# A change to a kernel

A Trainium2 kernel in raw Bass. Each change is traced through the code before it is run; then its result is given, and at the end why.

## The inputs

From the reference program:

~~~python
D_MODEL = 1024
BATCH = 1
SEQ = 256
DEPTH = 1
GLA_HEADS = 4
GLA_DK = 64
GLA_DV = 128
GLA_GATE_RANK = 16
GLA_GATE_TEMP = 16.0
GLA_CHUNK = 64
SWA_HEADS = 8
SWA_KV_HEADS = 2
SWA_HEAD_DIM = 64
SWA_WINDOW = 128
SWA_BLOCK = 128
PEER_HEADS = 8
PEER_N_KEYS = 128
PEER_N_EXPERTS = PEER_N_KEYS * PEER_N_KEYS
PEER_QUERY_DIM = 256
PEER_TOPK = 16
PEER_TOKEN_BLOCK = 128
RMS_EPS = 1e-6
GLA_QK_WIDTH = GLA_HEADS * GLA_DK
GLA_WIDTH = GLA_HEADS * GLA_DV
SWA_WIDTH = SWA_HEADS * SWA_HEAD_DIM
SWA_KV_WIDTH = SWA_KV_HEADS * SWA_HEAD_DIM
MIX_WIDTH = GLA_WIDTH + SWA_WIDTH
IN_WIDTH = 2 * GLA_QK_WIDTH + GLA_WIDTH + GLA_GATE_RANK + GLA_WIDTH + SWA_WIDTH + 2 * SWA_KV_WIDTH
DEPTH_2 = 2
N_HEADS = 8
HEAD_DIM = D_MODEL // N_HEADS
Q_LORA = 256
KV_LORA = 128
IDX_HEADS = 8
IDX_DIM = 64
IDX_TOPK_MAX = 256
N_KV_GROUPS = 2
HEADS_PER_GROUP = N_HEADS // N_KV_GROUPS
CMP_LEN = 32
CMP_STRIDE = 16
CMP_HID = 256
SLC_BLK = 64
N_SLC_MAX = 16
WIN = 512
D_FF = 4 * D_MODEL
Q_BLK = 128
def setup_inputs(seed=0):
    out = dict(first_inputs(seed))
    for name, value in second_inputs(seed + 1).items():
        if name != "x":
            out[name + "_2"] = value
    return out
def setup_inputs(seed=0):
    import zlib
    import numpy as np
    out = dict(_drawn_inputs(seed))
    spreads = {}
    factors = {'norm2_g': 3.291,
     'b_gla_alpha': 2.944,
     'gla_norm_g': 3.818,
     'swa_norm_g': 3.269,
     'g_attn_2': 2.708,
     'g_mlp_2': 15.709,
     'a_g_q_lat_2': 3.11,
     'a_g_kv_lat_2': 8.0,
     'a_g_k_idx_2': 3.164,
     'g_kv_shared_2': 200.0,
     'cmp_pos_k_2': 28.37,
     'g_final_2': 175.449,
     'cmp_pos_v_2': 64.0}
    for name, (base, spread) in spreads.items():
        noise = np.random.default_rng([zlib.crc32(name.encode()), seed]).standard_normal(out[name].shape)
        drawn = base * np.exp(spread * noise) if base else spread * noise
        out[name] = __import__('jax').numpy.asarray(drawn.astype(out[name].dtype))
    for name, factor in factors.items():
        out[name] = (out[name] * factor).astype(out[name].dtype)
    return out
~~~

## The kernel

This version passes the check below. Parts that the changes do not touch are left out, as marked.

~~~python
from contextlib import ExitStack
import concourse.bass as bass
from concourse import mybir
ALU = mybir.AluOpType
ACT = mybir.ActivationFunctionType
F32 = mybir.dt.float32
BF16 = mybir.dt.bfloat16
F32R = mybir.dt.float32r
U32 = mybir.dt.uint32
I32 = mybir.dt.int32
AX = mybir.AxisListType.X
P = 128
T = 256
TT = T // P
D = 1024
C = D // P
# ... lines 17 to 19 left out
GH, GK, GV, CHUNK, SUB = 4, 64, 128, 64, 16
# ... lines 21 to 24 left out
SH, SD = 8, 64
PH, NKEY, TOPK = 8, 128, 16
NH, HD = 8, 128
IH, IDIM, ITOP = 8, 64, 64
QL = 256
NB = 32
CL, CS, NCMP = 32, 16, 15
HID = 256
FF = 4096
BROW = 384
# ... lines 35 to 42 left out
MOD = 6 * C
ARING = 4
# ... lines 45 to 65 left out
BODY = 8
_COLS = [("b_ada", 48), ("n1", 8), ("n2", 8), ("b_alpha", 2), ("gla_g", 4), ("swa_g", 4), ("fin", 8),
         ("attn", 16), ("mlp", 16), ("q_lat", 2), ("kv_lat", 1), ("k_idx", 1), ("kv_sh", 8), ("fin2", 8),
         ("pos_k", 32), ("pos_v", 32)]
COL, _n = {}, 0
for _name, _k in _COLS:
    COL[_name] = _n
    _n += _k
NCOL = _n
NORMS = ["n1", "gla", "swa", "n2", "fin", "attn0", "lat", "mlp0", "attn1", "mlp1", "fin2"]
NORM = {n: i + 1 for i, n in enumerate(NORMS)}
def attention_units():
    units = [("swa", tt, j + 4 * half, 0, True, True) for tt in range(TT) for j in range(4) for half in range(2)]
    units += [("dsa", tt, h, 0, True, True) for tt in range(TT) for h in range(NH)]
    units += [("nsa", tt, h, b, b == 0, b == 1) for tt in range(TT) for h in range(NH) for b in range(2)]
    return units
UNITS = attention_units()
SPAN = {k: (min(i for i, u in enumerate(UNITS) if u[0] == k), 1 + max(i for i, u in enumerate(UNITS) if u[0] == k))
        for k in ("swa", "dsa", "nsa")}
# ... lines 85 to 91 stand in the diff
peer_read split_hi split_lo split_lo_pool x_hi x_split slice_hi slice_lo act_f32 act_hi gate_logits gates_exp lists_ready
lists_psum lists_copied ones_set onehots products combined weighted acc_done x_ready widx_psum
widx_copied rel_psum rel_relu rel_added causal_done relb_spread row_psum row_copied row_stored bias_loaded
bias_ready q_copied qabs_copied ckv_psum ckv_copied act_tiles hs_ready windows_ready hid_gelu hid_psum
hid_copied hid_spread kc_copied vc_ready gate_psum gate_exp cmp_psum cmp_shifted cmp_exp cmp_ready cmp_t
cmp_t_copied out_ready out_stored""".split()
def build(nc, xT_d, c_d, cols_d, ada_d, weights_d, small_d, alpha_d, keys_d, relb_d, onehot_d, sinks_d, out_d):
    ctx = ExitStack()
    with ctx:
# ... lines 101 to 112 left out
        s = {n: ctx.enter_context(nc.semaphore(n)) for n in SEMS}
        slot_full = [ctx.enter_context(nc.semaphore(f"slot_full{k}")) for k in range(RING)]
        ada_full = [ctx.enter_context(nc.semaphore(f"ada_full{k}")) for k in range(ARING)]
        ring = sb("ring", [P, RING, D])
        ring_lo = sb("ring_lo", [P, RING, D], F32R, where["ring"])
        ring_hi = sb("ring_hi", [P, 2, D], F32R)
        big = sb("big", [P, NKEY, T])
        XT = sb("XT", [P, C, T])
        Xh, Xl = sb("Xh", [P, C, T], F32R), sb("Xl", [P, C, T], F32R)
        scr = sb("scr", [P, 2 * D])
        sq = sb("sq", [P, C, T])
        R = sb("R", [P, 3 * T])
# ... lines 125 to 129 left out
        cols = sb("cols", [P, NCOL])
        mod = sb("mod", [P, 48])
        gain = sb("gain", [P, 2 * C])
        eps = sb("eps", [P, 1])
        stats = sb("stats", [P, 16])
        sinks = sb("sinks", [P, SH])
# ... lines 136 to 158 left out
        HTf = area("front", C, T)
        keysT = area("front", 2 * P)
        brow = area("front", NH, BROW)
        early = brow.rearrange("p a b -> p (a b)")
        Rg, Psw = early[:, 0:D], early[:, D:D + 4 * 288].rearrange("p (a b) -> p a b", b=288)
        aring = area("front", ARING, D)
        cs = area("front", D)
        walr = area("front", C, 16)
        walpha = area("front", 256)
# ... lines 168 to 189 left out
        relb = area("front", 8)
        oneh = area("front", BROW)
        relb_all = area("front", NH, P)
# ... lines 193 to 196 left out
        qi, qa = area("back", 4, T), area("back", NH, T)
# ... lines 198 to 202 left out
        KV = area("back", 12, T)
# ... lines 204 to 207 left out
        hx = area("back", 2, NH, 16)
        kc = area("back", 2 * NCMP)
        vcz = area("back", NH, P)
        gates = area("back", TT, 24)
        cmask, cbias = area("back", TT, 16), area("back", TT, 16)
        blk = area("back", NH)
        cS, cP = area("back", TT * NH, 16), area("back", TT * NH, 16)
        cst = area("back", 4, TT * NH)
# ... lines 216 to 220 left out
        pacc = ctx.enter_context(nc.psum_tensor("pacc", [P, C, T], F32))
        paccf = pacc[:, :, :].rearrange("p a b -> p (a b)")
        pu = ctx.enter_context(nc.psum_tensor("pu", [P, 2, 512], F32))
        pm = ctx.enter_context(nc.psum_tensor("pm", [P, 512], F32))
        pn = ctx.enter_context(nc.psum_tensor("pn", [P, 512], F32))
        iota_ps = paccf[:, 3 * 512:3 * 512 + P]
        row_dram = nc.dram_tensor("bias_row", (NH, P, BROW), F32, kind="Internal").ap()
        def slot(n):
            return ring[:, n % RING, :]
        def column(name, i=0):
            return cols[:, COL[name] + i:COL[name] + i + 1]
        def strided(view, dims):
            a = view.ap
            return bass.AP(tensor=view.tensor, offset=view.offset, ap=[list(a[0])] + [list(d) for d in dims])
        def spread(keys):
            a = keys.ap
# ... lines 237 to 242 stand in the diff
            return (paccf[:, 0:T], paccf[:, 1024:1024 + T])[k % 2] if k < GATED_FROM + GROUPS else (pm, pn)[k % 2][:, 0:T]
        def turned_psum(u):
            return paccf[:, (512, 1536)[u % 2]:(512, 1536)[u % 2] + T]
        def out_psum(w, rows):
            return paccf[rows, (1024, 0)[w % 2]:(1024, 0)[w % 2] + P]
# ... lines 248 to 251 left out
        halves = (slice(0, 512), slice(512, D))
        def split_high(act, name, k, g=None):
            n = SLOT[name] + k
            act.wait_ge(slot_full[n % RING], tick(g, BODY // RING * 16, 16 * (n // RING + 1)))
            act.wait_ge(s["slots_used"], tick(g, BODY, n - 1))
            for half in halves:
                nc.scalar.activation(ring_hi[:, n % 2, half], ring[:, n % RING, half], ACT.Copy).then_inc(s["split_hi"], 1)
        def split_low(eng, api, name, k, g=None):
            n = SLOT[name] + k
            for j, half in enumerate(halves):
                eng.wait_ge(s["split_hi"], tick(g, 2 * BODY, 2 * (SPLIT[name] + k) + j + 1))
                api.tensor_tensor(ring_lo[:, n % RING, half], ring[:, n % RING, half],
                                  ring_hi[:, n % 2, half], ALU.subtract).then_inc(s[LOW[name][0]], 1)
# ... lines 265 to 271 stand in the diff
                    sp.wait_ge(s["slots_used"], g * RING + (k + 1 - RING))
                    sp.dma_start(ring[:, k, :], weights_d[bass.ds(g * RING + k, 1), :, :].rearrange("a p n -> (a p) n"))\
                        .then_inc(slot_full[k], 16)
            sp.wait_ge(s["out_ready"], 1)
            sp.dma_start(out_d, sq[:, :, :].rearrange("p a b -> p (a b)")).then_inc(s["out_stored"], 16)
            sp.wait_ge(s["out_stored"], 16)
        @block.gpsimd
        def _(pool):
            n = [0]
            def step(ins):
                n[0] += 1
                ins.then_inc(s["chain_pool"], 1)
# ... lines 284 to 289 stand in the diff
                                         pattern=[[-1, P]], channel_multiplier=1))
            for half in range(2):
                m = mask64[half * 64:half * 64 + 64, :]
                step(nc.gpsimd.affine_select(out=m, in_=m, compare_op=ALU.is_ge, fill=0.0, base=0, pattern=[[1, CHUNK]],
                                             channel_multiplier=-1))
            step(nc.gpsimd.iota(iota_p, pattern=[[1, P]], base=0, channel_multiplier=0))
            step(nc.gpsimd.iota(iota_i, pattern=[[1, T]], base=-P, channel_multiplier=-1))
            step(nc.gpsimd.tensor_copy(iota[:, :], iota_p))
            step(nc.gpsimd.tensor_copy(ndist, iota_i))
            step(nc.gpsimd.affine_select(out=ndist, in_=ndist, compare_op=ALU.is_ge, fill=NEG, base=P,
# ... lines 300 to 306 stand in the diff
                        .then_inc(ada_full[k], 16)
            pool.wait_ge(s["x_split"], 2 * XSPLIT["w_out"] + 2)
            nc.gpsimd.memset(big[:, GATED_FROM:NKEY, :], 1.0).then_inc(s["ones_set"], 1)
            pool.wait_ge(s["slots_used"], SLOT["peer_q"])
            for i in range(2 * PH):
                split_low(pool, nc.gpsimd, "peer_q", i)
            with pool.Fori(0, NKEY // BODY) as g:
# ... lines 314 to 316 left out
            pool.wait_ge(s["row_stored"], 16)
            for h in range(NH):
                src = bass.AP(tensor=row_dram.tensor, offset=h * P * BROW + P - 1, ap=[[BROW - 1, P], [1, T]])
                pool.dma_start(Bt[:, h, :], src).then_inc(s["bias_loaded"], 16)
            pool.dma_start(small, small_d[:, :, 16:48]).then_inc(s["bias_loaded"], 16)
# ... lines 322 to 325 left out
            step(nc.gpsimd.affine_select(out=blk, in_=blk, compare_op=ALU.is_ge, fill=0.0, base=0,
                                         pattern=[[-16, NH]], channel_multiplier=1))
            step(nc.gpsimd.affine_select(out=blk, in_=blk, compare_op=ALU.is_ge, fill=0.0, base=15,
                                         pattern=[[16, NH]], channel_multiplier=-1))
            pool.wait_ge(s["bias_loaded"], 16 * (NH + 1))
            nc.gpsimd.affine_select(out=Bt, in_=Bt, compare_op=ALU.is_ge, fill=NEG, base=P,
                                    pattern=[[0, NH], [-1, T]], channel_multiplier=1).then_inc(s["bias_ready"], 1)
            pool.wait_ge(s["bias_ready"], 1)
            for tt in range(TT):
                n_key = (tt + 1) * P
                pool.wait_ge(s["rel_added"], NH * (tt + 1))
# ... lines 337 to 342 left out
        def _(pe):
            mm = nc.tensor.matmul
            def wait_slot(n):
                pe.wait_ge(slot_full[n % RING], 16 * (n // RING + 1))
            def project(n, e, rhs):
                wait_slot(n)
                if e >= 2:
                    pe.wait_ge(s["evacs"], e - 1)
# ... lines 351 to 353 left out
                last.then_inc(s["slots_used"], 1)
            def project_tokens(n, e, lhs):
                wait_slot(n)
                pe.wait_ge(s["evacs"], e - 1)
# ... lines 358 to 361 left out
                last.then_inc(s["slots_used"], 1)
            def norm_sum(k, chunks=C):
                pe.wait_ge(s["squares"], k)
                for c in range(chunks):
                    last = mm(pn[:, 0:T], ones[:, :], sq[:, c, :], start=(c == 0), stop=(c == chunks - 1))
                last.then_inc(s["sums"], 1)
            def split_ready(name, k, half, g):
                sem, before = LOW[name]
                pe.wait_ge(s[sem], tick(g, 2 * BODY, 2 * (before + k) + half + 1))
# ... lines 371 to 374 left out
            def up_slot(name, k, e, g, per_round, x=None):
                n = SLOT[name] + k
                pe.wait_ge(s["evacs"], tick(g, per_round, e - 1))
# ... lines 378 to 383 left out
                last.then_inc(s["slots_used"], 1)
            def down_slot(name, k, xh, xl, g):
# ... lines 386 to 390 left out
                last.then_inc(s["slots_used"], 1)
            def attend(kind, query, keys, values, extra=None):
                u0, u1 = SPAN[kind]
                def scores(u):
                    if u >= 4:
                        pe.wait_ge(s["att_biased"], u - 3)
                    mm(score_psum(u)[:, 0:keys_of(u)], query(u), keys(u), start=True, stop=True)\
# ... lines 398 to 407 left out
                def products(u):
# ... lines 409 to 418 left out
                    for k, (v, p) in enumerate(pairs):
                        last = mm(out, v, p, start=(k == 0 and UNITS[u][4]), stop=(k == len(pairs) - 1 and UNITS[u][5]))
                    last.then_inc(s["att_pv"], 1)
                for step in range(u0, u1 + 3):
                    if step < u1:
                        scores(step)
                    if u0 <= step - 2 < u1:
# ... lines 426 to 442 stand in the diff
                project(SLOT["w_in"] + i, USE["w_in"] + i, HTf)
                if i == 0:
                    pe.wait_ge(s["alr_copied"], 1)
                    for hp in range(HP):
                        last = mm(pn[:, hp * T:(hp + 1) * T], walpha[0:16, hp * P:(hp + 1) * P], alr[0:16, :],
                                  start=True, stop=True)
                    last.then_inc(s["z_psum"], 1)
            for i in range(13, 18):
                project_tokens(SLOT["w_in"] + i, USE["w_in"] + i, HTf)
            pe.wait_ge(s["gla_ops"], 1)
            pe.wait_ge(s["consts_made"], 1)
            def keys_at(h):
                return slice((h % 2) * 64, (h % 2) * 64 + 64)
            for h in range(GH):
                for c in range(NCHUNK):
                    for i in range(NSUB):
# ... lines 459 to 461 left out
                        last = mm((pm, pn)[h % 2][rows, col:col + SUB],
# ... lines 463 to 465 left out
            for hp in range(HP):
                for tt in range(TT):
                    last = nc.tensor.transpose(paccf[:, 512 + (hp * TT + tt) * P:512 + (hp * TT + tt + 1) * P],
# ... lines 469 to 471 left out
            for c in range(3):
                for h in range(GH):
                    rows = slice((c % 2) * 64, (c % 2) * 64 + 64)
                    base = 1024 + (c % 2) * 512 + (c // 2) * 256 + (h // 2) * GV
                    last = mm(paccf[keys_at(h), base:base + GV], klT[rows, h // 2, c // 2, keys_at(h)],
# ... lines 477 to 479 left out
            for h in range(GH):
                for c in range(NCHUNK):
                    rows = slice((c % 2) * 64, (c % 2) * 64 + 64)
                    base = (h * 2 + c // 2) * CHUNK
                    last = mm((pm, pn)[c % 2][:, base:base + CHUNK], vg[rows, c // 2, h, :],
# ... lines 485 to 496 left out
            mm(pn[:, :], ones[:, :], sq[:, 2:4, :], start=True, stop=True).then_inc(s["sums"], 1)
            pe.wait_ge(s["roots"], NORM["gla"])
# ... lines 499 to 510 left out
            pe.wait_ge(s["normed"], NORM["swa"])
# ... lines 512 to 514 left out
            pe.wait_ge(s["normed"], NORM["n2"])
            def key_scores(i):
                pe.wait_ge(s["evacs"], USE["peer_q"] + i + 1)
# ... lines 518 to 571 left out
            pe.wait_ge(s["normed"], NORM["attn0"])
            for i in range(4):
                project(SLOT["a_in"] + i, USE["a_in"] + i, HTb)
            pe.wait_ge(s["bias_loaded"], 16 * (NH + 1))
# ... lines 576 to 584 left out
            mm(pm[:, :], ones[:, :], sq[:, 2:4, :], start=True, stop=True).then_inc(s["sums"], 1)
            pe.wait_ge(s["normed"], NORM["lat"])
            for i in range(2):
# ... lines 588 to 593 left out
                last.then_inc(s["slots_used"], 1)
            n, e = SLOT["q_idx"], USE["q_idx"]
            wait_slot(n)
            pe.wait_ge(s["evacs"], e)
# ... lines 598 to 601 left out
            last.then_inc(s["slots_used"], 1)
# ... lines 603 to 610 left out
            last.then_inc(s["slots_used"], 1)
            pe.wait_ge(s["evacs"], e + 2)
# ... lines 613 to 629 left out
            last.then_inc(s["slots_used"], 1)
            for i in range(C):
                up_slot("a_o", i, USE["a_o"] + i, None, 0, "a_o" if i == 0 else None)
            def mlp(name):
                norm_sum(NORM[name])
                pe.wait_ge(s["normed"], NORM[name])
# ... lines 636 to 653 left out
            for kv in range(2):
                for i in range(8):
# ... lines 656 to 660 left out
                    last.then_inc(s["slots_used"], 1)
# ... lines 662 to 677 left out
            last.then_inc(s["slots_used"], 1)
# ... lines 679 to 686 left out
            pe.wait_ge(s["evacs"], USE["b_o"])
# ... lines 688 to 713 left out
        def _(act):
            n = [0]
            def step(ins):
                n[0] += 1
                ins.then_inc(s["chain_act"], 1)
                act.wait_ge(s["chain_act"], n[0])
            def f(out, in_, func, **k):
                return nc.scalar.activation(out, in_, func, **k)
            def squares(src, dst):
                f(dst, src, ACT.Square).then_inc(s["squares"], 1)
            def root(k, width=D):
                act.wait_ge(s["sums"], k)
                f(R[:, 0:T], pn[:, 0:T], ACT.Sqrt, scale=1.0 / width, bias=eps[:, 0:1]).then_inc(s["roots"], 1)
            def x_high(x, j):
                f(Xh[:, 4 * j:4 * j + 4, :], x, ACT.Copy).then_inc(s["x_hi"], 1)
# ... lines 729 to 731 left out
            def evac(n_slot, dst, src, **k):
                act.wait_ge(s["slots_used"], n_slot + 1)
                f(dst, src, k.pop("func", ACT.Copy), **k).then_inc(s["evacs"], 1)
            def attend(kind, out_of):
                u0, u1 = SPAN[kind]
                Sx, Px, PTx = (Ssw, Psw, PTsw) if kind == "swa" else (Sb, Pb, PTb)
                def exps(u):
# ... lines 739 to 742 left out
                    f(Px[:, u % 4, 0:wid], Sx[:, u % 4, 0:wid], ACT.Exp, bias=stats[:, u % 4:u % 4 + 1],
                      accum_out=stats[:, 4 + u % 4:5 + u % 4]).then_inc(s["att_exp"], 1)
                def copies(u):
# ... lines 746 to 748 left out
                    f(PTx[:, u % 2, 0:keys_of(u)], turned_psum(u)[:, 0:keys_of(u)],
                      ACT.Copy).then_inc(s["att_copied"], 1)
                def outs(u):
                    if UNITS[u][5]:
                        rows, dst = out_of(u)
                        w = OUTNO[u]
                        act.wait_ge(s["att_pv"], u + 1)
                        f(dst, out_psum(w, rows), ACT.Copy)\
                            .then_inc(s["att_out"], 1)
                for st in range(u0, u1 + 4):
                    if st < u1:
                        exps(st)
                    if u0 <= st - 2 < u1:
# ... lines 762 to 787 stand in the diff
            for i in range(18):
                e = USE["w_in"] + i
                src = entry(e)
                n_slot = SLOT["w_in"] + i
                if i < 2:
                    evac(n_slot, qg[:, i, :], src, scale=float(GK) ** -0.5)
                elif i < 4:
                    evac(n_slot, kg[:, i - 2, :], src)
                elif i < 8:
                    evac(n_slot, rs[:, i - 4, :], src, func=ACT.Silu)
                elif i < 12:
                    evac(n_slot, qs[:, i - 8, :], src, scale=float(SD) ** -0.5)
                elif i == 12:
                    evac(n_slot, ks, src)
                elif i < 17:
                    evac(n_slot, vg[:, :, i - 13, :], src.rearrange("p (a b) -> p a b", a=TT))
                else:
                    evac(n_slot, vs, src.rearrange("p (a b) -> p a b", a=TT))
            act.wait_ge(s["ex_ready"], 1)
            inv = 1.0 / GATE_TEMP
            f(zb, B, ACT.Exp, scale=inv)
            f(eqp, eqp, ACT.Exp, scale=inv)
            f(ebl, ebl, ACT.Exp, scale=inv)
            f(eb, strided(B[:, 0, CHUNK - 1:CHUNK], [[CHUNK, HP * NCHUNK]]), ACT.Exp, scale=inv)
            f(kp, kp, ACT.Exp, scale=inv).then_inc(s["ex_done"], 1)
            act.wait_ge(s["kl_psum"], 1)
            f(klT, paccf[:, 512:1024].rearrange("p (a b c) -> p a b c", a=HP, b=TT), ACT.Copy).then_inc(s["kl_copied"], 1)
            act.wait_ge(s["intra_psum"], 1)
            for par in range(2):
                dst = og.rearrange("p h (a b t) -> p h a b t", a=2, b=2)[:, :, :, par, :]
                last = f(dst, (pm, pn)[par][:, :].rearrange("p (h a t) -> p h a t", h=GH, a=2), ACT.Copy)
# ... lines 819 to 822 left out
            act.wait_ge(s["row_stored"], 16)
            f(Rg[:, 0:512], pm[:, :], ACT.Sqrt, scale=1.0 / GV, bias=eps[:, 0:1])
            f(Rg[:, 512:1024], pn[:, :], ACT.Sqrt, scale=1.0 / GV, bias=eps[:, 0:1]).then_inc(s["roots"], 1)
# ... lines 826 to 836 left out
            act.wait_ge(s["normed"], NORM["swa"])
# ... lines 838 to 845 left out
            act.wait_ge(s["normed"], NORM["n2"])
# ... lines 847 to 863 left out
            act.wait_ge(s["row_stored"], 16)
            def expert_tile(k, g=None):
                act.wait_ge(s["slots_used"], tick(g, BODY, SLOT["peer_u"] + k + 1))
                dst = big[:, k, :] if g is None else big[:, bass.ds(g * BODY + k, 1), :]
                f(dst, entry(USE["peer_u"] + k), ACT.Gelu).then_inc(s["evacs"], 1)
            def gated_tile(k, place, g=None):
                act.wait_ge(s["slots_used"], tick(g, BODY, SLOT["peer_u"] + k + 1))
                act.wait_ge(s["weighted"], tick(g, BODY, k - GATED_FROM + 1))
                f(place, entry(USE["peer_u"] + k), ACT.Gelu).then_inc(s["evacs"], 1)
            def value_slice(k, g=None):
                src = big[:, k, :] if g is None else big[:, bass.ds(g * BODY + k, 1), :]
                f(vh[:, k % 2, :], src, ACT.Copy).then_inc(s["slice_hi"], 1)
# ... lines 876 to 917 left out
            act.wait_ge(s["evacs"], USE["a_in"] + 4)
# ... lines 919 to 922 left out
            f(wi, pm[:, 0:TT * IH].rearrange("p (a b) -> p a b", a=TT), ACT.Copy,
              scale=float(IH) ** -0.5 * float(IDIM) ** -0.5).then_inc(s["widx_copied"], 1)
            act.wait_ge(s["sums"], NORM["lat"])
            f(R[:, 0:T], pn[:, 0:T], ACT.Sqrt, scale=1.0 / QL, bias=eps[:, 0:1])
            f(R[:, T:3 * T], pm[:, :], ACT.Sqrt, scale=1.0 / P, bias=eps[:, 0:1]).then_inc(s["roots"], 1)
            for i in range(2):
                act.wait_ge(s["slots_used"], SLOT["uq"] + i + 1)
                last = f(qT[:, 4 * i:4 * i + 4, :], pacc[:, 4 * i:4 * i + 4, :], ACT.Copy)
            last.then_inc(s["q_copied"], 1)
            act.wait_ge(s["slots_used"], SLOT["q_idx"] + 1)
            for j in range(2):
                f(qi[:, 2 * j:2 * j + 2, :], pu[:, (USE["q_idx"] + j) % 2, :].rearrange("p (a b) -> p a b", a=2), ACT.Copy)\
                    .then_inc(s["evacs"], 1)
            act.wait_ge(s["ckv_psum"], 1)
            f(ckvT, pn[:, 0:T].rearrange("p (a b) -> p a b", a=TT), ACT.Copy).then_inc(s["ckv_copied"], 1)
            act.wait_ge(s["slots_used"], SLOT["uk"] + 1)
            f(qa, pacc[:, :, :], ACT.Copy, scale=float(HD) ** -0.5).then_inc(s["qabs_copied"], 1)
# ... lines 940 to 947 left out
            act.wait_ge(s["slots_used"], SLOT["uv"] + 1)
# ... lines 949 to 951 left out
            def mlp(name, x_no, tiles):
# ... lines 953 to 955 left out
                act.wait_ge(s["normed"], NORM[name])
                both_high(HTb)
                def hidden_tile(k, g=None):
                    j, done = k % 4, (k // BODY) * 4 + k % 4
                    act.wait_ge(s["slots_used"], tick(g, BODY, SLOT[name] + k + 1))
                    f(relu_t[:, j, :], entry(USE[name] + j), ACT.Relu).then_inc(s["evacs"], 1)
                    act.wait_ge(s["evacs"], tick(g, 4, USE[name] + done + 1))
                    f(act_t[:, j, :], relu_t[:, j, :], ACT.Square).then_inc(s["act_f32"], 1)
                    act.wait_ge(s["act_f32"], tick(g, 4, tiles + done + 1))
                    f(act_h[:, j, :], act_t[:, j, :], ACT.Copy).then_inc(s["act_hi"], 1)
# ... lines 966 to 989 left out
            act.wait_ge(s["normed"], NORM["attn1"])
            both_high(HTb)
            for kv in range(2):
                act.wait_ge(s["slots_used"], SLOT[("w1k", "w1v")[kv]] + 8)
                f(hgelu[0:2 * NCMP, kv, :], (pm, pn)[kv][0:2 * NCMP, 0:HID], ACT.Gelu_apprx_tanh).then_inc(s["hid_gelu"], 1)
            act.wait_ge(s["hid_psum"], 1)
            f(hid.rearrange("p a b c -> p (a b) c"),
              paccf[:, 0:P].rearrange("p (a c) -> p a c", c=32)[:, :, 0:2 * NCMP], ACT.Copy).then_inc(s["hid_copied"], 1)
            act.wait_ge(s["slots_used"], SLOT["w2"] + 1)
            f(kc, pm[:, 64:64 + 2 * NCMP], ACT.Copy).then_inc(s["kc_copied"], 1)
# ... lines 1000 to 1006 left out
            f(gates, pm[:, 0:TT * 24].rearrange("p (a b) -> p a b", a=TT), ACT.Exp, scale=-1.0).then_inc(s["gate_exp"], 1)
# ... lines 1008 to 1010 left out
            f(pcT, pm[:, 0:T].rearrange("p (a b) -> p a b", a=TT), ACT.Copy).then_inc(s["cmp_t_copied"], 1)
# ... lines 1012 to 1023 left out
        def _(dve):
            v = nc.vector
            n = [0]
            def step(ins):
                n[0] += 1
                ins.then_inc(s["chain_dve"], 1)
                dve.wait_ge(s["chain_dve"], n[0])
# ... lines 1031 to 1037 left out
            def scaled(dst, src, gains, k, width=T):
                dve.wait_ge(s["roots"], k)
                step(v.reciprocal(R[:, 0:T], R[:, 0:T]))
                for c in range(len(gains)):
                    last = v.scalar_tensor_tensor(dst[:, c, :], src[:, c, :], gains[c], R[:, 0:T], ALU.mult, ALU.mult)
                return last
            def attend(kind, bias, gate=None, filler=None):
                u0, u1 = SPAN[kind]
                Sx, Px = (Ssw, Psw) if kind == "swa" else (Sb, Pb)
                def logits(u):
# ... lines 1048 to 1051 left out
                    bias(u, Sx[:, u % 4, 0:L], score_psum(u)[:, 0:L])
                    dve.wait_ge(s["att_biased"], u + 1)
                    wid = L + (1 if kind == "swa" else 0)
                    v.reduce_max(stats[:, u % 4:u % 4 + 1], Sx[:, u % 4, 0:wid], AX, negate=True)\
                        .then_inc(s["att_max"], 1)
                def normed(u):
                    dve.wait_ge(s["att_exp"], u + 1)
                    step(v.reciprocal(stats[:, 8 + u % 4:9 + u % 4], stats[:, 4 + u % 4:5 + u % 4]))
                    L = keys_of(u)
                    pr = Px[:, u % 4, 0:L]
                    if gate is None:
                        last = v.tensor_scalar(pr, pr, stats[:, 8 + u % 4:9 + u % 4], None, ALU.mult)
                    else:
                        last = v.tensor_scalar(pr, pr, stats[:, 8 + u % 4:9 + u % 4], gate(u), ALU.mult, ALU.mult)
                    last.then_inc(s["att_normed"], 1)
                for st in range(u0, u1 + 1):
                    if st < u1:
                        logits(st)
                    if u0 <= st - 1:
                        normed(st - 1)
                    if filler is not None:
                        filler(st - u0)
            v.memset(ones[:, :], 1.0)
            v.memset(zeros[:, :], 0.0)
# ... lines 1076 to 1098 stand in the diff
                last = v.tensor_tensor_scan(B[:, hp, :], scanmask, la[:, hp, :], 0.0, ALU.mult, ALU.add)
            step(last)
            NS = HP * T // SUB
            Bf = B.rearrange("p a b -> p (a b)")
            mid = strided(Bf[:, SUB // 2:SUB // 2 + 1], [[SUB, NS], [0, SUB]])
            v.tensor_tensor(eqp.rearrange("p a b -> p (a b)").rearrange("p (a b) -> p a b", b=SUB),
                            Bf.rearrange("p (a b) -> p a b", b=SUB), mid, ALU.subtract)
            by_chunk = Bf.rearrange("p (a b) -> p a b", b=CHUNK)
            lastb = strided(Bf[:, CHUNK - 1:CHUNK], [[CHUNK, HP * NCHUNK], [0, CHUNK]])
            v.tensor_tensor(ebl.rearrange("p a b -> p (a b)").rearrange("p (a b) -> p a b", b=CHUNK),
                            lastb, by_chunk, ALU.subtract)
            for i in range(NSUB):
                o = i * SUB + SUB // 2
                ref = strided(Bf[:, o:o + 1], [[CHUNK, HP * NCHUNK], [0, CHUNK]])
                last = v.tensor_tensor(kp[:, i, :].rearrange("p (a b) -> p a b", b=CHUNK), ref, by_chunk, ALU.subtract)
            step(last)
            v.tensor_scalar(kp, kp, 80.0 * GATE_TEMP, None, ALU.min).then_inc(s["ex_ready"], 1)
            modulation(2 * C, 18)
            dve.wait_ge(s["ex_done"], 1)
            dve.wait_ge(s["evacs"], 18)
            v.tensor_tensor(qe, qg, zb, ALU.mult)
            v.tensor_tensor(qp, qg, eqp, ALU.mult)
            v.tensor_tensor(kl, kg, ebl, ALU.mult)
            kgf = kg.rearrange("p a b -> p (a b)")
            for i in range(NSUB):
                last = v.tensor_tensor(kp[:, i, :], kp[:, i, :], kgf, ALU.mult)
            last.then_inc(s["gla_ops"], 1)
            modulation(2 * C + 18, 6)
            dve.wait_ge(s["gla_scores"], 1)
            dve.wait_ge(s["consts_made"], 1)
            for par in range(2):
                dst = pm_sb.rearrange("p (a b) c d -> p a b c d", b=2)[:, :, par, :, :]
                m = strided(mask64, [[0, 2], [0, TT], [1, CHUNK]])
                last = v.tensor_tensor(dst, (pm, pn)[par][:, 0:T].rearrange("p (a c d) -> p a c d", a=2, c=TT), m,
                                       ALU.mult)
            last.then_inc(s["gla_scores_masked"], 1)
            dve.wait_ge(s["state_psum"], 1)
            def added(c):
                base = 1024 + (c % 2) * 512 + (c // 2) * 256
                return paccf[:, base:base + 256].rearrange("p (a b) -> p a b", a=HP)
# ... lines 1139 to 1149 left out
            for par in range(2):
                src = paccf[:, 512 + par * 512:1024 + par * 512].rearrange("p (a t) -> p a t", a=2)[:, :, CHUNK:T]
                dst = ogh[:, :, par, CHUNK:T]
                last = v.tensor_tensor(dst, src, dst, ALU.add)
            last.then_inc(s["gla_o_ready"], 1)
            dve.wait_ge(s["roots"], NORM["gla"])
# ... lines 1156 to 1159 left out
            last.then_inc(s["normed"], 1)
            dve.wait_ge(s["normed"], NORM["gla"])
            v.tensor_tensor(og, og, rs, ALU.mult).then_inc(s["gla_done"], 1)
# ... lines 1163 to 1172 left out
            dve.wait_ge(s["ada_used"], MOD)
            step(v.tensor_tensor(mod[:, 16:48], mod[:, 16:48], cols[:, COL["b_ada"] + 16:COL["b_ada"] + 48], ALU.add))
# ... lines 1175 to 1177 left out
            v.tensor_copy(stats[:, 0:1], stats[:, 0:1]).then_inc(s["normed"], 1)
            x_low("w_out", os_, 1)
            def residual(name, gate=None):
                for i in range(C):
# ... lines 1182 to 1184 left out
                    dve.wait_ge(s["slots_used"], SLOT[name] + i + 1)
                    if gate is None:
                        v.tensor_tensor(XT[:, i, :], entry(e), XT[:, i, :], ALU.add).then_inc(s["evacs"], 1)
                    else:
                        v.scalar_tensor_tensor(XT[:, i, :], entry(e), gate(i), XT[:, i, :], ALU.mult, ALU.add)\
                            .then_inc(s["evacs"], 1)
                dve.wait_ge(s["evacs"], USE[name] + C)
                v.tensor_copy(stats[:, 0:1], stats[:, 0:1]).then_inc(s["x_ready"], 1)
# ... lines 1193 to 1196 left out
            last.then_inc(s["normed"], 1)
# ... lines 1198 to 1253 left out
            v.tensor_tensor(g3, g3, strided(mx[:, 0:1], [[1, 16], [0, 16]]), ALU.subtract).then_inc(s["gate_logits"], 1)
# ... lines 1255 to 1257 left out
            v.tensor_tensor(lists[:, 2, :, :].rearrange("p a (h k) -> p (a h) k", k=16), g3,
                            strided(mx[:, 0:1], [[1, 16], [0, 16]]), ALU.mult).then_inc(s["lists_ready"], 1)
# ... lines 1260 to 1278 left out
            def weigh(k, place, g=None):
                dve.wait_ge(s["evacs"], tick(g, BODY, USE["peer_u"] + k + 1))
                w = big[:, k, :] if g is None else big[:, bass.ds(g * BODY + k, 1), :].rearrange("p a b -> p (a b)")
                v.tensor_tensor(w, place, w, ALU.mult).then_inc(s["weighted"], 1)
            def slice_low(k, g=None):
                dve.wait_ge(s["slice_hi"], tick(g, BODY, k + 1))
                src = big[:, k, :] if g is None else big[:, bass.ds(g * BODY + k, 1), :].rearrange("p a b -> p (a b)")
                v.tensor_tensor(vl[:, k % 2, :], src, vh[:, k % 2, :], ALU.subtract).then_inc(s["slice_lo"], 1)
            v.tensor_copy(stats[:, 0:1], stats[:, 0:1]).then_inc(s["combined"], 2)
            v.tensor_copy(stats[:, 1:2], stats[:, 1:2]).then_inc(s["weighted"], 2)
# ... lines 1289 to 1327 left out
            scaled(XT, XT, [column("fin", c) for c in range(C)], NORM["fin"]).then_inc(s["x_ready"], 1)
            dve.wait_ge(s["x_ready"], 3)
            v.tensor_copy(stats[:, 0:1], stats[:, 0:1]).then_inc(s["normed"], 1)
            scaled(HTb, XT, [column("attn", c) for c in range(C)], NORM["attn0"]).then_inc(s["normed"], 1)
            dve.wait_ge(s["roots"], NORM["lat"])
# ... lines 1333 to 1336 left out
            v.scalar_tensor_tensor(ki, ki, column("k_idx"), R[:, 2 * T:3 * T], ALU.mult, ALU.mult)\
                .then_inc(s["normed"], 1)
            dve.wait_ge(s["widx_copied"], 1)
            for i in range(TT * IH):
# ... lines 1341 to 1343 left out
                if i % IH:
                    dve.wait_ge(s["rel_added"], i)
                    v.scalar_tensor_tensor(score[:, tt, 0:L], rel[:, i % 4, 0:L], wi[:, tt, h:h + 1], score[:, tt, 0:L],
                                           ALU.mult, ALU.add).then_inc(s["rel_added"], 1)
# ... lines 1348 to 1351 left out
            for r in range(ITOP // 8):
                for tt in range(TT):
                    L = (tt + 1) * P
                    src = score if r == 0 else work
                    last = v.max(top8[:, tt, :], src[:, tt, 0:L])
                step(last)
                for tt in range(TT):
                    L = (tt + 1) * P
                    src = score if r == 0 else work
# ... lines 1361 to 1367 left out
            def dsa_bias(u, S, ps):
# ... lines 1369 to 1371 left out
                v.tensor_tensor(S, S, selb[:, tt, 0:L], ALU.add).then_inc(s["att_biased"], 1)
# ... lines 1373 to 1377 left out
            def mlp_out(name, k):
                scaled(HTb, XT, [column("mlp", (0 if name == "mlp0" else C) + c) for c in range(C)], NORM[name])\
                    .then_inc(s["normed"], 1)
# ... lines 1381 to 1400 left out
                v.tensor_tensor(XT[:, :, :], pacc[:, :, :], XT[:, :, :], ALU.add).then_inc(s["x_ready"], 1)
# ... lines 1402 to 1404 left out
            v.tensor_copy(stats[:, 0:1], stats[:, 0:1]).then_inc(s["hs_ready"], 1)
# ... lines 1406 to 1410 left out
            last.then_inc(s["normed"], 1)
# ... lines 1412 to 1414 left out
            dve.wait_ge(s["evacs"], USE["kv"] + 4)
            for kv in range(2):
                for g in range(2):
                    src = strided(KV[:, 2 * kv + g, 0:1], [[1, CL], [CS, NCMP]])
# ... lines 1419 to 1424 left out
            for j in range(2):
                for g in range(2):
                    src = strided(hid[:, 1, j, g * NCMP:g * NCMP + 1], [[0, 4], [1, NCMP]])
# ... lines 1428 to 1431 left out
            dve.wait_ge(s["slots_used"], SLOT["w2"] + 1)
# ... lines 1433 to 1463 left out
            def nsa_bias(u, S, ps):
                L = keys_of(u)
                v.tensor_tensor(S, ps, Bt[:, UNITS[u][2], T - L:T], ALU.add).then_inc(s["att_biased"], 1)
# ... lines 1467 to 1473 left out
            scaled(sq, XT, [column("fin2", c) for c in range(C)], NORM["fin2"]).then_inc(s["out_ready"], 1)
def kernel(**inputs):
# ... lines 1476 to 1479 left out
    def tiles(w):
        return w.reshape(C, P, -1, P).transpose(2, 1, 0, 3).reshape(-1, P, D)
# ... lines 1482 to 1485 left out
    qs = qs.reshape(D, SH, SD)[:, pair].reshape(D, -1)
    w_out = a["w_out"][0]
    w_out = np.concatenate([w_out[:512], w_out[512:].reshape(SH, SD, D)[pair].reshape(512, D)])
    swa_g = a["swa_norm_g"][0].reshape(SH, SD)[pair].reshape(-1)
    u = a["peer_u"][0].reshape(NKEY, NKEY, C, P).transpose(1, 3, 2, 0).reshape(NKEY, P, D)
    v = a["peer_v"][0].reshape(NKEY, NKEY, D).transpose(1, 0, 2)
# ... lines 1492 to 1494 left out
    def rows2(w):
        return w.reshape(2, P, -1, 512).transpose(2, 1, 0, 3).reshape(-1, P, D)
    def mlp(l):
        up = tiles(a["w_up_2"][l]).reshape(-1, 4, P, D)
        down = a["w_down_2"][l].reshape(-1, 4, P, D)
        return np.concatenate([up, down], axis=1).reshape(-1, P, D)
    def w1(w):
        return w.reshape(8, 4, P, HID).transpose(0, 2, 1, 3).reshape(8, P, D)
    w2 = np.concatenate([w.reshape(2, P, P).transpose(1, 0, 2).reshape(P, 256)
                         for w in (a["cmp_w2_k_2"], a["cmp_w2_v_2"])] + [np.zeros((P, 512), np.float32)], axis=1)[None]
    b_in = a["b_w_in_2"][0]
    weights = np.concatenate([
        tiles(np.concatenate([qg, kg, rg, qs, ks, vg, vs], axis=1)), tiles(w_out),
        tiles(a["w_peer_q"][0]), u, v, a_tiles, rows2(a["a_w_uq_2"][0].reshape(QL, -1)),
        rows2(a["a_w_q_idx_2"][0].reshape(QL, -1)), a["a_w_uk_2"][0].transpose(2, 1, 0).reshape(1, P, D),
        a["a_w_uv_2"][0].reshape(1, P, D), tiles(a["a_w_o_2"][0]), mlp(0), tiles(a["w_kv_shared_2"])[list(KV_TILES)],
        w1(a["cmp_w1_k_2"]), w1(a["cmp_w1_v_2"]), w2, tiles(b_in[:, :D]), tiles(a["b_w_o_2"][0]), mlp(1)])
    assert weights.shape == (NSLOT, P, D)
# ... lines 1513 to 1521 stand in the diff
        a["cmp_pos_k_2"].T, a["cmp_pos_v_2"].T], axis=1)
    dist = np.maximum(255 - np.arange(BROW), 0)
    exact = NB // 2
    ratio = np.log(np.maximum(dist, 1).astype(np.float32) / np.float32(exact)) / np.float32(np.log(4096 / exact))
    large = exact + (ratio * np.float32(NB - exact)).astype(np.int32)
    bucket = np.where(dist < exact, dist, np.minimum(large, NB - 1))
# ... lines 1528 to 1534 stand in the diff
    }
    arrays = {"in_" + k: np.ascontiguousarray(x) for k, x in arrays.items()}
    nc = bacc.Bacc("TRN2", target_bir_lowering=False, num_devices=1)
    args = [nc.dram_tensor(k, x.shape, mybir.dt.from_np(x.dtype), kind="ExternalInput").ap() for k, x in arrays.items()]
    args.append(nc.dram_tensor("outT", (P, C * T), F32, kind="ExternalOutput").ap())
    build(nc, *args)
    r = run_bass_kernel_spmd(nc, [arrays], core_ids=[0])
    return r.results[0]["outT"].reshape(P, C, T).transpose(2, 1, 0).reshape(1, T, D)
~~~

## The check

Each version is built for the chip and then run in the instruction-level simulator with its race detector on. The run must end, and the outputs must be finite and agree with the reference within bounds. A version can fail by a data race, a semaphore race, a deadlock, NaN or inf, wrong values, a read of memory that it has not written, or a refusal by the build. The simulator fills memory that was never written with NaN and refuses most reads of bytes that still belong to an earlier tile.

## Change 1, to the kernel above

~~~diff
--- before.py
+++ after.py
@@ -85,7 +85,7 @@
 OUTNO = []
 for _u in UNITS:
     OUTNO.append((OUTNO[-1] if OUTNO else -1) + (1 if _u[4] else 0))
-SEMS = """inputs_loaded consts_made casts_made c_silu ada_used chain_dve chain_act chain_pool slots_used evacs alr_psum
+SEMS = """c_loaded x_loaded cols_loaded small_loaded xn_ready h_scaled h_chunks consts_made casts_made c_silu ada_used chain_dve chain_act chain_pool slots_used evacs alr_psum
 alr_copied z_psum squares sums roots normed la_parts ex_ready ex_done gla_ops kl_psum kl_copied gla_scores
 gla_scores_masked state_psum states_ready intra_psum inter_psum intra_copied gla_o_ready gla_done att_scored
 att_biased att_max att_exp att_normed att_transposed att_copied att_pv att_out peer_scored peer_copied
@@ -237,6 +237,8 @@
             return bass.AP(tensor=keys.tensor, offset=keys.offset, ap=[list(a[0]), [1, 4], [0, P]])
         def score_psum(u):
             return (pm[:, 0:T], pn[:, 0:T], pu[:, 0, 0:T], pu[:, 1, 0:T])[u % 4]
+        def row_bank(h):
+            return paccf[:, h % 2 * 512:(h % 2 + 1) * 512]
         def entry(e):
             return pu[:, e % 2, 0:T]
         def slab_psum(k):
@@ -265,7 +267,14 @@
         block = ctx.enter_context(nc.Block())
         @block.sync
         def _(sp):
+            for dst, src, sem in ((cols[:, :], cols_d, "cols_loaded"), (relb[0:NB, :], relb_d, "small_loaded"),
+                                  (oneh[0:NB, :], onehot_d, "small_loaded"), (walr, small_d[:, :, 0:16], "small_loaded"),
+                                  (walpha[0:16, :], alpha_d, "small_loaded"), (keysT, keys_d, "small_loaded"),
+                                  (sinks[:, :], sinks_d.partition_broadcast(P), "small_loaded")):
+                sp.dma_start(dst, src).then_inc(s[sem], 16)
             for k in range(RING):
+                if k < 2:
+                    sp.wait_ge(s["ada_used"], 2 * C - 4 + 2 * k)
                 sp.dma_start(ring[:, k, :], weights_d[k, :, :]).then_inc(slot_full[k], 16)
             with sp.Fori(1, NSLOT // RING) as g:
                 for k in range(RING):
@@ -284,6 +293,11 @@
                 pool.wait_ge(s["chain_pool"], n[0])
             for k in range(ARING):
                 pool.dma_start(aring[:, k, :], ada_d[k, :, :]).then_inc(ada_full[k], 16)
+            with pool.Fori(1, 2 * C // ARING) as g:
+                for k in range(ARING):
+                    pool.wait_ge(s["ada_used"], g * ARING + (k + 1 - ARING))
+                    pool.dma_start(aring[:, k, :], ada_d[bass.ds(g * ARING + k, 1), :, :].rearrange("a p n -> (a p) n"))\
+                        .then_inc(ada_full[k], 16)
             step(nc.gpsimd.memset(ident[:, :], 0.0))
             step(nc.gpsimd.memset(mask64, 1.0))
             step(nc.gpsimd.affine_select(out=ident[:, :], in_=ident[:, :], compare_op=ALU.not_equal, fill=1.0, base=0,
@@ -300,7 +314,7 @@
                                          pattern=[[-1, T]], channel_multiplier=1))
             nc.gpsimd.affine_select(out=ndist, in_=ndist, compare_op=ALU.is_ge, fill=NEG, base=-1,
                                     pattern=[[1, T]], channel_multiplier=-1).then_inc(s["consts_made"], 1)
-            with pool.Fori(1, MOD // ARING) as g:
+            with pool.Fori(2 * C // ARING, MOD // ARING) as g:
                 for k in range(ARING):
                     pool.wait_ge(s["ada_used"], g * ARING + (k + 1 - ARING))
                     pool.dma_start(aring[:, k, :], ada_d[bass.ds(g * ARING + k, 1), :, :].rearrange("a p n -> (a p) n"))\
@@ -426,17 +440,17 @@
                         transposes(step - 2)
                     if u0 <= step - 3 < u1:
                         products(step - 3)
-            pe.wait_ge(s["inputs_loaded"], 16 * 9)
+            pe.wait_ge(s["casts_made"], 1)
+            norm_sum(NORM["n1"])
+            pe.wait_ge(s["small_loaded"], 16 * 6)
             pe.wait_ge(s["relb_spread"], 1)
             for h in range(NH):
                 if h >= 2:
                     pe.wait_ge(s["row_copied"], h - 1)
-                mm((pm, pn)[h % 2][:, 0:BROW], relb_all[0:NB, h, :], oneh[0:NB, :], start=True, stop=True)\
+                mm(row_bank(h)[:, 0:BROW], relb_all[0:NB, h, :], oneh[0:NB, :], start=True, stop=True)\
                     .then_inc(s["row_psum"], 1)
-            pe.wait_ge(s["row_copied"], NH)
-            norm_sum(NORM["n1"])
-            pe.wait_ge(s["normed"], NORM["n1"])
             for c in range(C):
+                pe.wait_ge(s["h_chunks"], c + 1)
                 last = mm(pm[0:16, 0:T], walr[:, c, :], HTf[:, c, :], start=(c == 0), stop=(c == C - 1))
             last.then_inc(s["alr_psum"], 1)
             for i in range(13):
@@ -762,26 +776,30 @@
                         copies(st - 2)
                     if u0 <= st - 4 < u1:
                         outs(st - 4)
-            for dst, src in ((cs, c_d.partition_broadcast(P)), (XT[:, :, :], xT_d), (cols[:, :], cols_d), (walr, small_d[:, :, 0:16]),
-                             (walpha[0:16, :], alpha_d), (keysT, keys_d), (relb[0:NB, :], relb_d),
-                             (oneh[0:NB, :], onehot_d), (sinks[:, :], sinks_d.partition_broadcast(P))):
-                act.dma_start(dst, src).then_inc(s["inputs_loaded"], 16)
-            act.wait_ge(s["inputs_loaded"], 16 * 9)
+            act.dma_start(cs, c_d.partition_broadcast(P)).then_inc(s["c_loaded"], 16)
+            act.dma_start(XT[:, :, :], xT_d).then_inc(s["x_loaded"], 16)
             act.wait_ge(s["casts_made"], 1)
+            act.wait_ge(s["c_loaded"], 16)
             f(cs, cs, ACT.Silu).then_inc(s["c_silu"], 1)
+            act.wait_ge(s["x_loaded"], 16)
             squares(XT[:, :, :], sq[:, :, :])
+            root(NORM["n1"])
             for h in range(NH):
                 act.wait_ge(s["row_psum"], h + 1)
-                f(brow[:, h, :], (pm, pn)[h % 2][:, 0:BROW], ACT.Copy).then_inc(s["row_copied"], 1)
-            act.wait_ge(s["row_copied"], NH)
-            act.dma_start(row_dram.rearrange("h p n -> p h n"), brow).then_inc(s["row_stored"], 16)
-            root(NORM["n1"])
+                f(brow[:, h, :], row_bank(h)[:, 0:BROW], ACT.Copy).then_inc(s["row_copied"], 1)
+            act.wait_ge(s["xn_ready"], 1)
+            for c in range(C):
+                act.wait_ge(s["h_scaled"], c + 1)
+                f(HTf[:, c, :], HTf[:, c, :], ACT.Identity, bias=mod[:, 2 * c + 1:2 * c + 2],
+                  scale=mod[:, 2 * c:2 * c + 1]).then_inc(s["h_chunks"], 1)
             act.wait_ge(s["alr_psum"], 1)
             f(alr[0:16, :], pm[0:16, 0:T], ACT.Copy).then_inc(s["alr_copied"], 1)
             act.wait_ge(s["z_psum"], 1)
             for hp in range(HP):
                 last = f(zb[:, hp, :], pn[:, hp * T:(hp + 1) * T], ACT.Identity, bias=column("b_alpha", hp))
             step(last)
+            act.wait_ge(s["row_copied"], NH)
+            act.dma_start(row_dram.rearrange("h p n -> p h n"), brow).then_inc(s["row_stored"], 16)
             step(f(zab, zb, ACT.Abs))
             step(f(zab, zab, ACT.Exp, scale=-1.0))
             f(zln, zab, ACT.Ln, bias=ones[:, 0:1]).then_inc(s["la_parts"], 1)
@@ -1076,23 +1094,34 @@
             v.memset(scanmask, 1.0)
             step(v.memset(eps[:, :], EPS))
             v.memset(strided(scanmask[:, 0:1], [[CHUNK, NCHUNK]]), 0.0).then_inc(s["casts_made"], 1)
-            dve.wait_ge(s["inputs_loaded"], 16 * 9)
-            v.tensor_copy(relb_all[0:NB, :, :], strided(relb[0:NB, 0:1], [[1, NH], [0, P]])).then_inc(s["relb_spread"], 1)
             def modulation(first, count):
                 for n in range(first, first + count):
                     dve.wait_ge(ada_full[n % ARING], 16 * (n // ARING + 1))
                     v.tensor_tensor_reduce(out=aring[:, n % ARING, :], in0=aring[:, n % ARING, :], in1=cs, scale=1.0, scalar=0.0,
                                            op0=ALU.mult, op1=ALU.add, accum_out=mod[:, n:n + 1]).then_inc(s["ada_used"], 1)
+            dve.wait_ge(s["cols_loaded"], 16)
+            first = cols[:, COL["b_ada"]:COL["b_ada"] + 2 * C]
+            step(v.tensor_scalar(strided(first[:, 0:1], [[2, C]]), strided(first[:, 0:1], [[2, C]]), 1.0, None, ALU.add))
             dve.wait_ge(s["c_silu"], 1)
-            modulation(0, 2 * C)
-            dve.wait_ge(s["ada_used"], 2 * C)
-            step(v.tensor_tensor(mod[:, 0:16], mod[:, 0:16], cols[:, COL["b_ada"]:COL["b_ada"] + 16], ALU.add))
-            step(v.tensor_scalar(gain[:, 0:8], mod[:, 8:16], 1.0, None, ALU.add))
-            step(v.tensor_tensor(gain[:, 0:8], gain[:, 0:8], cols[:, COL["n1"]:COL["n1"] + 8], ALU.mult))
-            step(scaled(HTf, XT, [gain[:, c:c + 1] for c in range(C)], NORM["n1"]))
+            modulation(0, 6)
+            dve.wait_ge(s["small_loaded"], 16 * 6)
+            v.tensor_copy(relb_all[0:NB, :, :], strided(relb[0:NB, 0:1], [[1, NH], [0, P]])).then_inc(s["relb_spread"], 1)
+            dve.wait_ge(s["roots"], NORM["n1"])
+            step(v.reciprocal(R[:, 0:T], R[:, 0:T]))
             for c in range(C):
-                last = v.tensor_scalar(HTf[:, c, :], HTf[:, c, :], mod[:, c:c + 1], None, ALU.add)
-            last.then_inc(s["normed"], 1)
+                last = v.scalar_tensor_tensor(HTf[:, c, :], XT[:, c, :], column("n1", c), R[:, 0:T], ALU.mult, ALU.mult)
+            last.then_inc(s["xn_ready"], 1)
+            for c in range(3):
+                dve.wait_ge(s["ada_used"], 6)
+                v.tensor_tensor(mod[:, 2 * c:2 * c + 2], mod[:, 2 * c:2 * c + 2], first[:, 2 * c:2 * c + 2], ALU.add)\
+                    .then_inc(s["h_scaled"], 1)
+            for c in range(3, C):
+                modulation(2 * c, 2)
+                dve.wait_ge(s["ada_used"], 2 * c + 2)
+                v.tensor_tensor(mod[:, 2 * c:2 * c + 2], mod[:, 2 * c:2 * c + 2], first[:, 2 * c:2 * c + 2], ALU.add)\
+                    .then_inc(s["h_scaled"], 1)
+            dve.wait_ge(s["h_chunks"], C)
+            v.memset(stats[:, 0:1], 0.0).then_inc(s["normed"], 1)
             dve.wait_ge(s["la_parts"], 1)
             step(v.scalar_tensor_tensor(la, zb, 0.0, zln, ALU.min, ALU.subtract))
             for hp in range(HP):
@@ -1513,9 +1542,10 @@
     small = np.concatenate([alr, a_in[:, 448:456], b_in[:, D:]], axis=1).reshape(C, P, 48).transpose(1, 0, 2)
     def cols(x):
         return x.reshape(-1, P).T
+    by_chunk = [i for c in range(C) for i in (C + c, c)] + list(range(2 * C, MOD))
     k_idx_g = a["a_g_k_idx_2"][0]
     columns = np.concatenate([
-        cols(a["b_ada"][0]), cols(a["norm1_g"][0]), cols(a["norm2_g"][0]), cols(a["b_gla_alpha"][0]),
+        cols(a["b_ada"][0])[:, by_chunk], cols(a["norm1_g"][0]), cols(a["norm2_g"][0]), cols(a["b_gla_alpha"][0]),
         cols(a["gla_norm_g"][0]), cols(swa_g), cols(a["final_g"]), cols(a["g_attn_2"].reshape(-1)),
         cols(a["g_mlp_2"].reshape(-1)), cols(a["a_g_q_lat_2"][0]), cols(a["a_g_kv_lat_2"][0]),
         cols(np.concatenate([k_idx_g, k_idx_g])), cols(a["g_kv_shared_2"]), cols(a["g_final_2"]),
@@ -1528,7 +1558,7 @@
     onehot = (bucket[None, :] == np.arange(NB)[:, None]).astype(np.float32)
     arrays = {
         "xT": a["x"][0].reshape(T, C, P).transpose(2, 1, 0),
-        "c": a["c"][0], "cols": columns, "ada": a["w_ada"][0].T.reshape(MOD, P, D),
+        "c": a["c"][0], "cols": columns, "ada": a["w_ada"][0].T.reshape(MOD, P, D)[by_chunk],
         "weights": weights, "small": small, "w_alpha": a["w_gla_alpha"][0],
         "keys": np.concatenate([a["peer_keys_1"][0].T, a["peer_keys_2"][0].T], axis=1),
         "rel_bias": a["rel_bias_2"], "bucket_onehot": onehot, "sinks": a["swa_sinks"][0],
~~~

### Trace

1. The hunks, in order.
   - SEMS: `inputs_loaded` becomes `c_loaded`, `x_loaded`, `cols_loaded`, `small_loaded`; `xn_ready`, `h_scaled`, `h_chunks` are new.
   - `row_bank(h)`: PSUM banks 0 and 1 of `paccf`.
   - Sync queue: seven input DMAs, then waits on `ada_used` before ring slots 0 and 1.
   - Pool: ada tiles 4 to 15 are fetched before the constants; the later loop starts at `2 * C // ARING`.
   - PE: `norm_sum` moves first, bias rows use `row_bank`, and the `walr` products wait per chunk on `h_chunks`.
   - ACT: two input DMAs, an early root, a scale-and-shift of `HTf`, and a later `row_stored` DMA.
   - DVE: `mod` columns are interleaved, `h_scaled` counts chunks, and `normed` comes from a memset.
   - Host: `by_chunk` permutes `b_ada` and `w_ada`.

2. Semaphore totals. `small_loaded` gets relb, oneh, walr, walpha, keysT and sinks: 6 × 16 = 96, and both waits are `16 * 6`. The Trainium skill's DMA page says partial counts over several transfers do not show which landed; here only the full total is waited on. `cols_loaded`, `c_loaded` and `x_loaded` each carry one DMA and are waited at 16. No ambiguous wait appears.

3. Ada ring. The first four tiles go out unconditionally. Loop g=1, k=0 waits for `ada_used` 1 and refills slot 0 with tile 4; g=2, k=1 waits for 6 and loads tile 9, whose slot held tile 5; g=3, k=3 waits for 12 and loads tile 15. The second loop begins g=4, k=0 at 13 and loads tile 16. It ends at g=11 with tile 47. `ada_full[n % ARING]` at `16 * (n // ARING + 1)` matches, with one load in flight per slot.

4. Is there a cycle at startup? DVE sets `casts_made`, waits on cols and adds 1 to the scale biases. ACT needs `casts_made` and `c_loaded`, giving `c_silu`. DVE runs tiles 0 to 5; tiles 4 and 5 need only counts 1 and 2. DVE then takes `small_loaded`, gives `relb_spread`, and waits on `roots` 1. ACT reaches squares after x, PE sums, and ACT roots, none of which needs DVE beyond `casts_made`. PE's rows need `relb_spread`, given before DVE's root wait. ACT copies eight rows, then waits `xn_ready`, which follows roots. No wait points backwards.

5. Sync queue waits: slot 0 needs `ada_used` 12, slot 1 needs 14. The input DMAs stand before these, and reaching 16 needs no weight slot, since `modulation(2 * c, 2)` for c=3..7 waits only on ada tiles. So this closes too.

6. Chunk handshake. c=0..2: wait `ada_used` 6, add bias, `h_scaled` 1..3. c=3: tiles 6, 7, wait 8, `h_scaled` 4. c=7: tiles 14, 15, wait 16, `h_scaled` 8. ACT chunk c waits c+1, then writes `HTf[:, c, :]` and raises `h_chunks`; PE chunk c waits c+1. DVE waits for 8 and raises `normed` to 1, so `NORM` counts stay. The accumulator columns are waited on before the add, as the skill's stale same-engine read warning demands. ACT cannot touch `HTf` before DVE's last write, because of `act.wait_ge(s["xn_ready"], 1)`.

7. Arithmetic. `by_chunk` is `C + c, c`, so `mod` column 2c is scale and 2c+1 is shift. The old code added 1 to `mod[:, 8:16]` for gain and added `mod[:, c]` as shift: the same roles. The `+1` goes once onto even bias columns 0, 2, ..., 14, held by `step`. ACT computes `func(scale * in + bias)` with `in` = x·n1·R, matching the old product. The list has 16 + 32 = 48 entries, and columns 16 to 47 keep their order. The biases and the rows of `ada` use one permutation. `gain[:, 0:8]` loses its writer; its printed reader was the removed `scaled` call.

8. PSUM. The bias rows take 384 of 512 fp32 in bank h % 2. Row h=2 waits `row_copied` 1 and h=7 waits 6, so each bank is drained first. Does PE reuse bank 1 before row 7 is copied? The next printed write there is the `klT` transpose at 512, long after `h_chunks` 8, which ACT raises after all row copies on its strict FIFO. `iota_ps` is bank 3. In `pn`, the norm sum is read by root before ACT copies alr, and the `z_psum` product follows `alr_copied`. `pm` now holds only alr there. Banks stay apart.

9. First reads. `norm_sum` reads `ones`, written by DVE before `casts_made`, which PE now waits for; `eps` is under `step` before it, and ACT waits for it too. `XT` is read by DVE after `roots`, which follows ACT's `x_loaded` wait. `column("b_alpha")` on ACT follows `h_scaled`, given by DVE after `cols_loaded`. PE has its own wait for `walr`, `walpha`, `oneh` and `keysT`. `sinks` reach ACT through `row_psum` and DVE directly.

10. `brow`. The store to `row_dram` now comes after `zb`, still behind `row_copied` NH. `Rg` aliases `brow`; `act.wait_ge(s["row_stored"], 16)` stands before the write of `Rg`. Pool's reads of `row_dram` wait on the same count. Nothing else printed overwrites `brow` in between.

11. Constants made later. Formerly ada tile 4 implied the Pool constants, except for the last `affine_select` on `ndist`; now tiles 4 to 15 do not. Who reads `ident`, `mask64` or `ndist` before another order? PE has `consts_made` before the GLA scores and DVE has it before `mask64`; tile 16 also comes after the constants. The remaining question is whether `iota_p` or `iota_i` share bytes with a buffer written by ACT between `h_chunks` and there. Their definitions are left out, so that stays unresolved rather than a fault.

12. Operands. `scale` and `bias` as `[P, 1]` pointers are legal for ACTIVATE. `strided(first[:, 0:1], [[2, C]])` steps elements along the partition only, and stays within 16 columns. In-place Identity on one chunk reads and writes the same elements. The DVE adds take two SBUF inputs starting at partition 0, so the quadrant hang does not arise. Pool touches no PSUM.

13. Weighing. No printed line gives a race, a cycle or a wrong column. The riskiest new access is ACT's read of `mod` and in-place write of `HTf`, closed by `act.wait_ge(s["h_scaled"], c + 1)` after `xn_ready`. The residual doubt is a scratch alias of the delayed Pool constants, which would show as a data race. The forecast is a pass.

Verdict before the run: it passes the check (chance of passing: 82 in 100).

### Result

The version passed the check. It also gave the right result on a Trainium2 chip.

## Why change 1 passed

A near version read memory that it had not written, or went out of bounds:

~~~text
RuntimeError: Attempt to read data for sbuf tensor stats_68 (id: 25) accessed memory that's uninitialized
~~~

From that version to this one:

~~~diff
--- before.py
+++ after.py
@@ -1122,5 +1122,5 @@
                     .then_inc(s["h_scaled"], 1)
             dve.wait_ge(s["h_chunks"], C)
-            v.tensor_copy(stats[:, 0:1], stats[:, 0:1]).then_inc(s["normed"], 1)
+            v.memset(stats[:, 0:1], 0.0).then_inc(s["normed"], 1)
             dve.wait_ge(s["la_parts"], 1)
             step(v.scalar_tensor_tensor(la, zb, 0.0, zln, ALU.min, ALU.subtract))
~~~

The easiest place to break was the end of the new DVE block. The removed code raised `normed` on a real write, `last.then_inc(s["normed"], 1)` after the shift of `HTf`. Now ACT does the shift, so DVE needs an instruction of its own to carry the increment. The near version used `v.tensor_copy(stats[:, 0:1], stats[:, 0:1])`, which reads its operand. At that point no printed line has written `stats`: its printed writers, apart from later copies of this same form, are `reduce_max`, `accum_out` and the `reciprocal`, which belong to attention and come later.

The message names `stats_68` as uninitialized, and the two versions differ only in that line, so the pair is pinned. The passing `v.memset(stats[:, 0:1], 0.0)` has no input. The other printed carriers of this form, such as the one before `x_low("w_out", os_, 1)`, stand after SWA attention has written the tile.

The rule is the stated check, under which a version can fail by a read of memory that it has not written. The copied value is not used before attention overwrites it, so harm on a chip is unlikely (near version not run there).

The order of the data rests on `act.wait_ge(s["h_scaled"], c + 1)` and `pe.wait_ge(s["h_chunks"], c + 1)`.

The trace in hindsight. The ada counts, the ring waits 12 and 14, and the banks recount correctly. The pass rests on steps 4 to 8, which close the startup cycle, the chunk handshake, the permutation and the PSUM reuse.

The trace missed the place that really broke. Step 1 notes that `normed` comes from a memset and step 6 counts it, but step 9, on first reads, never asks whether `stats` was written by then.

Step 11 rested on left-out lines; the pass settles, in the simulator, its doubt over `iota_p` and `iota_i`. Step 13's residual alias doubt is settled the same way. The chip run gave the right result, which proves no absence of races.

To carry over. When work moves to another engine and a dummy instruction is left to carry a semaphore increment, check that its operand was written before that point, with a wait or an explicit drain to order the two, or that the instruction reads nothing and overwrites nothing still in use.
